# A change to a kernel

A Trainium2 kernel in raw Bass. Each change is traced through the code before it is run; then its result is given, and at the end why.

## The inputs

From the reference program:

~~~python
D_MODEL = 1024
BATCH = 1
SEQ = 512
DEPTH = 2
MLA_HEADS = 4
QK_NOPE_DIM = 128
QK_ROPE_DIM = 64
QK_HEAD_DIM = QK_NOPE_DIM + QK_ROPE_DIM
V_HEAD_DIM = 128
Q_LORA_RANK = 256
KV_LORA_RANK = 128
ROPE_THETA = 10000.0
SB_HEADS = 4
SB_HEAD_DIM = 128
D_FF = 2816
CONV_WIDTH = 3
BLOCK_Q = 128
SUB = 16
N_SUB = BLOCK_Q // SUB
EPS = 1e-6
N_MOD = 6
MLA_WIDTH = MLA_HEADS * V_HEAD_DIM
SB_WIDTH = SB_HEADS * SB_HEAD_DIM
IN_SPLITS = (Q_LORA_RANK, KV_LORA_RANK, QK_ROPE_DIM, SB_WIDTH, SB_WIDTH, SB_WIDTH, D_MODEL, D_MODEL)
D_IN = sum(IN_SPLITS)
IN_SPLIT_POINTS = [sum(IN_SPLITS[:i + 1]) for i in range(len(IN_SPLITS) - 1)]
CTX_LEN = 256
GRID_W = 64
N_MIXERS = 2
N_HEADS = 16
N_KV_HEADS = 4
HEAD_DIM = D_MODEL // N_HEADS
KV_GROUP = N_HEADS // N_KV_HEADS
ROPE_PAIRS_PER_AXIS = HEAD_DIM // 4
Q_BLOCK = 128
CONV_WIDTH_2 = 31
CONV_PAD = CONV_WIDTH_2 // 2
D_FF_2 = (((8 * D_MODEL + 2) // 3 + 255) // 256) * 256
N_CONV_LAYERS = (DEPTH + N_MIXERS - 1) // N_MIXERS
def setup_inputs(seed=0):
    out = dict(first_inputs(seed))
    for name, value in second_inputs(seed + 1).items():
        if name != "x":
            out[name + "_2"] = value
    return out
def setup_inputs(seed=0):
    import zlib
    import numpy as np
    out = dict(_drawn_inputs(seed))
    spreads = {}
    factors = {'g_norm1': 8.0,
     'b_in': 6.863,
     'g_q_lat': 8.0,
     'g_kv_lat': 8.0,
     'g_q_head': 8.0,
     'g_k_head': 8.0,
     'g_norm2': 6.708,
     'b_conv': 6.88,
     'conv_b_pw1_2': 64.0,
     'conv_b_dw_2': 200.0,
     'conv_ln_g_2': 23.632,
     'conv_ln_b_2': 64.0,
     'conv_b_pw2_2': 64.0,
     'attn_q_g_2': 64.0,
     'attn_k_g_2': 64.0,
     'ctx_2': 4.085,
     'c_ctx_2': 4.177,
     'b_mod_2': 8.0,
     'norm_g_2': 6.834,
     'conv_w_pw1_2': 2.775,
     'conv_w_dw_2': 2.767,
     'attn_wq_2': 2.731,
     'attn_wk_2': 2.722}
    for name, (base, spread) in spreads.items():
        noise = np.random.default_rng([zlib.crc32(name.encode()), seed]).standard_normal(out[name].shape)
        drawn = base * np.exp(spread * noise) if base else spread * noise
        out[name] = __import__('jax').numpy.asarray(drawn.astype(out[name].dtype))
    for name, factor in factors.items():
        out[name] = (out[name] * factor).astype(out[name].dtype)
    return out
~~~

## The kernel

This version passes the check below. Parts that the changes do not touch are left out, as marked.

~~~python
import math
import numpy as np
import concourse.bass as bass
from concourse import mybir
ALU = mybir.AluOpType
ACT = mybir.ActivationFunctionType
AX = mybir.AxisListType
F32 = mybir.dt.float32
F32R = mybir.dt.float32r
I32 = mybir.dt.int32
P = 128
EPS = 1e-6
# ... lines 13 to 18 stand in the diff
        self.at = {}
        self.raised = {}
        self.sems = {}
        self.banks = {}
        self.squares, self.square_free = [], {}
        self.h_reader, self.h_before = [None], {}
        self.tmp_slot = {}
    def mark(self, name, *event, by=1):
        self.raised[name] = self.raised.get(name, 0) + by
        assert (name, event) not in self.at, (name, event)
        self.at[name, event] = self.raised[name]
        return self.sems[name], by
    def ready(self, name, *event):
        if self.known is None:
            return self.sems[name], self.at.get((name, event), 1)
        return self.sems[name], self.known[name, event]
def constants(theta, rope_half, seq, grid_w, pairs):
# ... lines 36 to 56 left out
    where = np.where((pair < pairs)[:, None], (t // grid_w)[None, :], (t % grid_w)[None, :]).astype(np.float32)
# ... lines 58 to 60 left out
def write(nc, a, out, tally):
    mark, ready = tally.mark, tally.ready
    _, SEQ, D = a["x"].shape
    CTX = a["ctx_2"].shape[1]
    DEPTH = a["w_in"].shape[0]
    KD = D // P
    QL = a["g_q_lat"].shape[1] // P
    HEADS, NOPE, ROPE = 4, 128, 64
    FF = a["w_down"].shape[1]
    FC = FF // P
    FH = FC // 2
    PARTS = ((0, 6), (6, FH))
    QT = SEQ // P
# ... lines 74 to 80 stand in the diff
    table, CST, turn = constants(10000.0, ROPE // 2, SEQ, 64, HD // 4)
    cst_dram = nc.inline_tensor(table)
    turn_dram = nc.inline_tensor(turn)
    def sb(name, shape, dt=F32):
        return nc.alloc_sbuf_tensor(name, [P, *shape], dt)
    cst = sb("cst", [table.shape[1]])
    BOTH = SEQ + CTX
# ... lines 88 to 94 stand in the diff
        vec_rows.append((row, n, src, dup))
    def rows_of(ap):
        return ap.rearrange("(n p) -> n p", p=P)
    for l in range(DEPTH):
        vector(("b_mod", 1, l), rows_of(a["b_ada"][l]), 6 * KD)
# ... lines 100 to 124 left out
    def vec(name, i=0, n=1):
        c = vec_at[name] + i
        return vcols[:, c:c + n]
    def const(name, lo=0, n=None):
        c, w = CST[name]
        return cst[:, c + lo:c + (w if n is None else lo + n)]
# ... lines 131 to 137 left out
    hl_base = nc.sbuf_base
    Hl = sb("Hl", [KD, SEQ], F32R)
    RAW, WS, TM = 3, 3, 3
# ... lines 141 to 144 left out
    SQ = [sb(f"sq{i}", [SEQ]) for i in range(2)]
    TB = [sb(f"tmp{i}", [SEQ]) for i in range(TM)]
    tmp_base = nc.sbuf_base - TM * SEQ * 4
# ... lines 148 to 196 left out
    acc_at = [at(f"mod_acc{i}", 56 + 8 * i, [MOD_COLS]) for i in range(2)]
    MOD_ACC = {(1, 1, 0): acc_at[0], (1, 1, 1): acc_at[1], (1, 1, 2): acc_at[0], (2, 1, 1): acc_at[1], (2, 1, 2): acc_at[1]}
    ACC_BEFORE = {(1, 1, 2): (1, 1, 0), (2, 1, 1): (1, 1, 1), (2, 1, 2): (2, 1, 1)}
    Y = at("Y", 64, [KD, SEQ])
    SPAN = SEQ + PAD + CTX
# ... lines 202 to 208 stand in the diff
    U = [at(f"U{i}", 3.25 * i, [SPAN + 2 * PAD]) for i in range(2)]
    CV = at("CV", 6.5, [KD, SPAN])
# ... lines 211 to 216 stand in the diff
    vt_c = [at(f"vt_c{i}", 16 + i, [CTX]) for i in range(2)]
    KT = (SEQ + CTX) // P
    q_parts = at("q_parts", 0, [2 * KD, SEQ], F32R)
    k_hi, k_lo = at("k_hi", 32, [KVH, SEQ + CTX], F32R), at("k_lo", 44, [KVH, SEQ + CTX], F32R)
    v_parts = at("v_parts", 56, [KT, KVH, 3, HD], F32R)
    heads_in = [at(f"heads_in{i}", 74 + 2 * i, [SEQ]) for i in range(3)] + [spare]
    p2 = [nc.alloc_sbuf_tensor_at(f"p2{i}", [P, SEQ + CTX], F32, offset=int(hl_base + 8 * KB + 3 * KB * i)) for i in range(2)]
# ... lines 224 to 242 left out
    for row, n, src, dup in vec_rows:
        while n:
# ... lines 245 to 252 left out
            row, n = row + k, n - k
    for n in (["bank_full%d" % b for b in range(8)] + ["bank_free%d" % b for b in range(8)]
              + ["raw_in%d" % r for r in range(RAW)]
              + ["w0_in%d" % i for i in range(KD)] + SIGNALS):
        tally.sems[n] = nc.alloc_semaphore(n)
# ... lines 258 to 260 left out
    def full(job):
        return ready("bank_full%d" % bank_of[job], *job)
    def free(job):
        return tally.sems["bank_free%d" % bank_of[job]], use_of[job]
    def fill(job):
        return mark("bank_full%d" % bank_of[job], *job)
    def empty(job):
        return tally.sems["bank_free%d" % bank_of[job]], 1
    def bank(job, n=SEQ):
        if n > SEQ:
            return banks2(job, n)
        return PS[:, bank_of[job], 0:n]
# ... lines 273 to 296 left out
        return key[0] in BLOCK_1_SLABS or key[0:2] == ("dn", 1)
    def low_ready(key):
        return ready("w_low_pool" if by_pool(key) else "w_low", key)
    block_cm = nc.Block()
    block = block_cm.__enter__()
# ... lines 302 to 308 stand in the diff
            if ring in ("work", "pair"):
                size = 2 if ring == "pair" else 1
                b = turn_of["work"]
                b += b % size
                b %= 6
                turn_of["work"] = (b + size) % 6
            else:
                b, size = {"stat": 6, "mod": 7}[ring], 1
            begin_at(job, b, size)
# ... lines 318 to 338 left out
        def gemm(job, w, xh, xl, n, cols=slice(0, P), start=True, stop=True, each=None):
# ... lines 340 to 353 left out
        def both(job, w, i, cols, x, c, first, last, streams="xc"):
# ... lines 355 to 359 left out
        def linear_both(job, src, c_tag, kind="split"):
# ... lines 361 to 368 left out
        def linear_pair_both(tag, *two):
            c_tag = (*tag[:-1], "c")
            hc = h_of(c_tag)
            tally.h_before[tag] = tally.h_before[c_tag] = tally.h_reader[0]
            ws = []
            for job, src, kind in two:
                begin(job, "pair")
                ws.append(slab(job, k_p(src), KD, src.shape[1], kind))
            tally.h_reader[0] = two[1][0]
            for s, t in (("x", tag), ("c", c_tag)):
                for i in range(KD):
                    pe.wait_ge(*ready("h_low", t, i))
                    for (job, _, _), w in zip(two, ws):
                        mm = both(job, w, i, slice(0, P), (Hh[:, i, :], Hl[:, i, :]), (hc[0][:, i, :], hc[1][:, i, :]),
                                  i == 0, i == KD - 1, s)
                        if s == "c" and i == KD - 1:
                            mm.then_inc(*fill(job))
                            release[job] = full(job)
        def linear_trio_both(tag, *three_jobs):
            c_tag = (*tag[:-1], "c")
            hc = h_of(c_tag)
            tally.h_before[tag] = tally.h_before[c_tag] = tally.h_reader[0]
            ws = []
            def take(job, src, kind):
                begin(job, "pair")
                ws.append((job, slab(job, k_p(src), KD, src.shape[1], kind)))
            def products(job, w, i, s):
                return both(job, w, i, slice(0, P), (Hh[:, i, :], Hl[:, i, :]), (hc[0][:, i, :], hc[1][:, i, :]),
                            i == 0, i == KD - 1, s)
            take(*three_jobs[0])
            take(*three_jobs[1])
            for i in range(KD):
                pe.wait_ge(*ready("h_low", tag, i))
                for job, w in ws:
                    products(job, w, i, "x")
            take(*three_jobs[2])
            for i in range(KD):
                products(*ws[2], i, "x")
            for n, (job, w) in enumerate(ws):
                for i in range(KD):
                    if n == 0:
                        pe.wait_ge(*ready("h_low", c_tag, i))
                    mm = products(job, w, i, "c")
                mm.then_inc(*fill(job))
                release[job] = full(job)
            tally.h_reader[0] = ws[2][0]
        def linear_pair(tag, n, *two):
# ... lines 416 to 421 left out
            for i in range(KD):
                pe.wait_ge(*ready("h_low", tag, i))
# ... lines 424 to 431 left out
        def stat(job, parts, n, matrix="ones"):
            for ev, lo, hi, first, final in parts:
                if first:
                    begin(job, "stat" if stream(job) == "x" else "mod")
                pe.wait_ge(*ready("squares", ev))
                i = len(tally.squares) % 2
                tally.squares.append(ev)
                mm = pe.matmul(bank(job, n), const(matrix)[lo:hi, :], SQ[i][lo:hi, 0:n], start=first, stop=final,
                               skip_group_check=True)
# ... lines 441 to 443 left out
                else:
                    mm.then_inc(*mark("squares_used", ev))
                    tally.square_free[ev] = lambda ev=ev: ready("squares_used", ev)
        def token_stat(job, part, n, first, final):
            for t in range(n // P):
                mm = pe.matmul(PS[:, bank_of[job], t:t + 1], part[:, t * P:(t + 1) * P], const("ones", 0, 1),
                               start=first and t == 0, stop=final, skip_group_check=True)
            return mm
        def token_rows(*tags, fill_in=(1, 2), own_banks=False):
            keep_warm(fill_in[0])
            for tag in tags:
                job, s = ("r", tag), stream(("ss", tag))
                begin(job, ("stat" if s == "x" else "mod") if own_banks else "work")
                pe.wait_ge(*ready("stat_r", tag))
                for t in range(NS[s] // P):
                    mm = pe.transpose(bank(job)[:, t * P:(t + 1) * P], TOKENS[s][3][:, t:t + 1].broadcast_to([P, P]),
                                      const("ident"))
                mm.then_inc(*fill(job))
            keep_warm(fill_in[1])
        def summed_stat(tag, c, n):
            job, ev = ("ss", tag), (tag, c)
            if c > 0:
                i = len(tally.squares) % 2
                tally.squares.append(ev)
                tally.square_free[ev] = lambda: ready("sums", ev)
            if c == KD - 1:
                begin(job, "stat" if stream(job) == "x" else "mod")
                pe.wait_ge(*ready("sums", (tag, c - 1)))
                token_stat(job, STATS[stream(job)][0], n, True, False)
# ... lines 473 to 478 stand in the diff
            else:
                stat(("ss", tag), [((tag, c), 0, P, c == 0, c == KD - 1)], n)
            if c == KD - 1 and tag in WARM_AFTER:
                keep_warm(WARM_AFTER[tag])
        def norm_stats(tag, c):
            for s in ("x", "c"):
                one = (tag[0], (*tag[1][:-1], s)) if tag[0] == "post" else (*tag[:-1], s)
# ... lines 486 to 491 stand in the diff
                pe.wait_ge(*free(holder[b]))
            holder[b] = None
            for _ in range(count):
                pe.matmul(PS[:, b, :], const("ident"), cst[:, 0:512], start=True, stop=True)
        queue, pace = [], [0, 1]
# ... lines 497 to 516 left out
        def mod_total(block_of):
# ... lines 518 to 520 left out
            for j in range(4):
                mm = pe.matmul(PS[32 * j:32 * j + 1, bank_of[job], :], const("ones", 0, 1),
                               MOD_ACC[block_of][:, 512 * j:512 * (j + 1)], start=True, stop=True,
                               skip_group_check=True)
# ... lines 525 to 533 left out
        def mod_turn(block_of):
            job = ("mod_t", *block_of)
            begin(job)
            pe.wait_ge(*free(("mod", *block_of)))
# ... lines 538 to 540 left out
        def mods():
            pace[0] += 1
            if queue and (pace[0] % pace[1] == 0 or queue[0][0] in ("total", "turn")):
                what, block_of, r = queue.pop(0)
                if what == "rows":
                    pe.wait_ge(*ready("mod_w_in", block_of, r))
                    mm = mod_rows(block_of, r, mod_w)
                    if r == KD - 1:
                        mm.then_inc(*fill(("mod", *block_of)))
# ... lines 550 to 577 left out
        def last_turns(j):
            tag = ("post", ("ffn", 1, "x"))
            job, ev = ("ss", tag), (tag, j)
# ... lines 581 to 590 left out
            if j == KD - 1:
                begin(job, "stat")
                pe.wait_ge(*ready("sums", (tag, j - 1)))
                pe.wait_ge(*ready("squares", ev))
# ... lines 595 to 640 left out
        def down(name, w_src, half, n, stat_tag, after=None):
# ... lines 642 to 644 left out
            for j in range(KD):
                job = (*name, half, j)
                begin(job)
                for p, (lo, hi) in enumerate(PARTS):
# ... lines 649 to 653 left out
                    if p == 0:
                        mm.then_inc(*mark("w_used", key))
# ... lines 656 to 669 left out
        def conv_both():
            for j in range(KD):
                w = {x: a["conv_w_pw1_2"][0, :, c0 + j * P:c0 + (j + 1) * P] for x, c0 in (("a", 0), ("g", D))}
                if j == 0:
                    third = a["conv_w_pw1_2"][0, :, P:2 * P]
                    linear_trio_both(("n", 0, "x"), *((("pw1" + x, "x", j), w[x], "split") for x in "ag"),
                                     (("pw1a", "x", 1), third, "split"))
                else:
# ... lines 678 to 701 stand in the diff
            token_rows(*(("post", ("conv", s)) for s in "xc"), fill_in=(1, 4))
# ... lines 703 to 709 stand in the diff
                for q in range(first, QUADS):
# ... lines 711 to 717 stand in the diff
            for c in range(KD):
                norm_stat(tag, c, n)
        def attention_inputs():
            tag, c_tag = ("n", 1, "x"), ("n", 1, "c")
            wk = lambda p: a["attn_wk_2"][0, :, p * P:(p + 1) * P]
            linear_pair_both(tag, *((("k2", "x", p), wk(p), "split") for p in range(2)))
            jobs = attention_jobs
            head_stat(jobs[0])
            for i in range(2, len(jobs) + 1):
                if i < len(jobs):
                    name, _, g = job = jobs[i]
# ... lines 729 to 740 left out
        def head_stat(one):
            name, _, g = one
# ... lines 743 to 746 left out
            pe.matmul(bank(job), const("swap_pair"), head_in(one)[:, :], start=True, stop=True).then_inc(*fill(job))
# ... lines 748 to 768 left out
        def up_latents(l):
# ... lines 770 to 788 left out
            for pair in range(2):
# ... lines 790 to 796 left out
                for h in range(2):
                    job = ("qn", l, 2 * pair + h)
                    begin(job)
                    gemm(job, w, ql_h, ql_l, SEQ, slice(h * P, (h + 1) * P)).then_inc(*fill(job))
                job = ("qr", l, pair)
                begin(job)
                gemm(job, w, ql_h, ql_l, SEQ, slice(2 * P, 3 * P)).then_inc(*fill(job))
                release[key] = full(job)
        def stick_scores(l, h):
            for job, kbs in zip([("z", l, h, i) for i in range(3)], ((0,), (1, 3), (2,))):
# ... lines 807 to 809 left out
                for kb in kbs:
# ... lines 811 to 813 left out
                    mm = pe.matmul(o, k_sb[:, h, kb * P:(kb + 1) * P], q_sb[:, h, kb * P:], start=True, stop=True,
                                   skip_group_check=True)
# ... lines 816 to 839 left out
        def stick_breaking(l):
# ... lines 841 to 852 left out
            def y(h):
# ... lines 854 to 858 left out
                for kb in range(QT):
                    mm = pe.matmul(bank(job)[:, kb * P:SEQ], v_sb[:, kb, h * P:(h + 1) * P],
                                   tl[h % 2][:, off[kb]:off[kb] + SEQ - kb * P], start=kb == 0, stop=kb == QT - 1,
                                   skip_group_check=True)
# ... lines 863 to 944 left out
        def gqa_attend():
            tiles = [(h, i) for h in range(G_HEADS) for i in range(QT)]
            def scores(n, h, i):
# ... lines 948 to 954 left out
                for k in (k_hi, k_lo):
                    pe.matmul(PS[:, b, :], q, k[:, g, 0:SEQ], start=k is k_hi, stop=k is k_lo, skip_group_check=True)
                    mm = pe.matmul(PS[:, b + 1, 0:CTX], q, k[:, g, SEQ:], start=k is k_hi, stop=k is k_lo,
                                   skip_group_check=True)
# ... lines 959 to 1066 left out
    def first_slab(tag):
        return {"n1": ("kv", tag[1]), "n2": ("up", tag[1], 0, 0), "f": ("up1", *tag[1:], 0), "ln": ("pw2", tag[1], 0),
                "n": (("pw1a", "k2")[tag[1]] if tag[0] == "n" else "", tag[-1], 0)}[tag[0]]
# ... lines 1070 to 1073 left out
    def halves(slab, src, dst):
        _, _, k, w, kind = slab
# ... lines 1076 to 1080 left out
    def _(dve):
# ... lines 1082 to 1087 left out
        sr, newton = {"x": None, "c": None}, {"x": None, "c": None}
        tmp_free, tmp_n = {}, {"one": 0, "both": 0}
        def after(inst, name, *event):
            inst.then_inc(*mark(name, *event))
            return tally.sems[name], tally.at[name, event]
# ... lines 1093 to 1095 left out
        def ahead(key):
            for k, i in slabs_ahead(key, done):
                mod_work(done[0])
                if by_pool(k):
                    continue
                src, high = halves(slab_of[k], raw[number[k] % RAW], Wh[i])
                _, low = halves(slab_of[k], raw[number[k] % RAW], Wl[i])
                dve.wait_ge(*ready("w_high", k))
                dve.tensor_tensor(low, src, high.bitcast(F32), ALU.subtract).then_inc(*mark("w_low", k))
        def mod_work(slab_n):
            while mod_events and mod_events[0][2] <= slab_n:
                what, block_of, _, r = mod_events.pop(0)
# ... lines 1108 to 1111 left out
        def mod_sum(block_of, r):
# ... lines 1113 to 1119 left out
            else:
                dve.wait_ge(*ready("mod_sum", block_of, r - 1))
                one = dve.scalar_tensor_tensor(acc, mod_w[:, :], c, acc, ALU.mult, ALU.add)
# ... lines 1123 to 1143 left out
        def tmp(event, ring="one"):
# ... lines 1145 to 1150 left out
        def rstd(job, n, count):
            s = stream(job)
            tag, by_token = job[1], job[1] in BY_TOKEN
            v, y, t, r = (TOKENS if by_token else STATS)[s]
            n = n // P if by_token else n
            sums_over[job] = count, newton[s]
            dve.wait_ge(*ready("stat_ln", job))
            if newton[s]:
                dve.wait_ge(*newton[s])
            dve.tensor_scalar(v[:, 0:n], bank(job, n), 1.0 / count, EPS, ALU.mult, ALU.add).then_inc(*empty(job))
            dve.wait_ge(*free(job))
            dve.wait_ge(*ready("stat_y", job))
            done_ = own(dve.tensor_tensor(t[:, 0:n], y[:, 0:n], y[:, 0:n], ALU.mult))
            dve.wait_ge(*done_)
            done_ = own(dve.scalar_tensor_tensor(t[:, 0:n], v[:, 0:n], -0.5, t[:, 0:n], ALU.mult, ALU.mult))
            dve.wait_ge(*done_)
            if sr[s] and not by_token:
                dve.wait_ge(*sr[s])
            root_ = dve.scalar_tensor_tensor(r[:, 0:n], t[:, 0:n], 1.5, y[:, 0:n], ALU.add, ALU.mult)
            done_ = after(root_, "stat_r", tag) if by_token else own(root_)
            dve.wait_ge(*done_)
            newton[s] = done_
        def sum_squares(tag, c):
            if 0 < c < KD - 1:
                s, ev = stream(("ss", tag)), (tag, c)
# ... lines 1176 to 1181 left out
        def scaled(o, x, g, n, rows=slice(0, P), s="x", r=None):
            return dve.scalar_tensor_tensor(o, x, g, STATS[s][3][rows, 0:n] if r is None else r, ALU.mult, ALU.mult)
        def norm_to_h(tag, n, g, sh, gains=None, ring="one", rooted=False):
# ... lines 1185 to 1199 left out
            for c in range(KD):
                slot[c], o = tmp(("h", tag, c), ring)
                one = scaled(o[:, 0:n], XS[s][:, c, 0:n], g(c), n, s=s, r=bank(("r", tag), n) if by_token else None)
                if by_token:
                    one.then_inc(*(empty(("r", tag)) if c == KD - 1 else mark("h_pre", tag, c)))
# ... lines 1205 to 1209 left out
        def norms_to_h(kind, l, ring="both"):
# ... lines 1211 to 1232 left out
        def post_norm(tag, n, src, gg, ring="one"):
            s = tag[-1]
            row, prev = ("r", ("post", tag)), None
            dve.wait_ge(*full(row))
            x = XS[s]
            def add(c, i, t):
# ... lines 1239 to 1241 left out
            for c in range(KD):
# ... lines 1243 to 1246 left out
                else:
                    t.then_inc(*empty(row))
# ... lines 1249 to 1258 left out
        def conv_both():
# ... lines 1260 to 1266 left out
            dve.wait_ge(*ready("pads", 1))
            def gate(j):
# ... lines 1269 to 1273 left out
                if j >= 2:
                    dve.wait_ge(*ready("shifted", j - 2, 3, 3))
                dve.scalar_tensor_tensor(u[:, PAD:PAD + SEQ], bank(a_), b, SL[j % 2][:, 0:SEQ], ALU.add, ALU.mult)
                dve.scalar_tensor_tensor(u[:, C_AT + PAD:C_AT + PAD + CTX], bank(a_, BOTH)[:, SEQ:], b, SL[j % 2][:, SEQ:],
                                         ALU.add, ALU.mult).then_inc(*empty(a_))
                dve.wait_ge(*free(a_))
            def add_pe_taps(j, own_taps):
# ... lines 1281 to 1286 stand in the diff
                i, odd = tmp(("conv", j), "both")
                accs = [CV[:, j, :], odd[:, :]]
                t = [own(dve.tensor_scalar(accs[0], u[:, 0:SPAN], vec("w_dw", j), vec("b_dw", j), ALU.mult, ALU.add)),
                     own(dve.tensor_scalar(accs[1], u[:, 1:1 + SPAN], vec("w_dw", KD + j), None, ALU.mult))]
# ... lines 1291 to 1296 stand in the diff
                    t[tap % 2] = own(dve.scalar_tensor_tensor(accs[tap % 2], u[:, tap:tap + SPAN], vec("w_dw", tap * KD + j),
                                                              accs[tap % 2], ALU.mult, ALU.add))
                dve.wait_ge(*t[0])
                dve.wait_ge(*t[1])
                own_taps = tmp_free[i] = own(dve.tensor_tensor(accs[0], accs[0], accs[1], ALU.add))
# ... lines 1302 to 1304 left out
            where = {"x": slice(0, SEQ), "c": slice(C_AT, SPAN)}
            for s in ("x", "c"):
                job, n = ("mean", s), NS[s]
                dve.wait_ge(*full(job))
                for c in range(KD):
                    ins = dve.scalar_tensor_tensor(CV[:, c, where[s]], bank(job, n), -1.0 / D, CV[:, c, where[s]],
# ... lines 1311 to 1323 stand in the diff
            for j in range(KD):
                ahead(("pw2", "x", j))
                for s in ("x", "c"):
                    sum_squares(("post", ("conv", s)), j - 1)
            post_norms(("conv",), 0, 8)
# ... lines 1329 to 1334 left out
        def ffn_both():
            norms_to_h("f", 0)
            for lo, hi in F_GROUPS:
                for f in range(lo, hi):
# ... lines 1339 to 1344 left out
                    dve.tensor_tensor(o[:, 0:BOTH], SL[f % 2][:, :], bank(u3, BOTH), ALU.mult).then_inc(*empty(u3))
                    dve.wait_ge(*ready("g_high", "both", f))
                    low_of(gb_l[:, f - lo, :], gb_h[:, f - lo, :], i, BOTH, "g_low", "both", f)
                for j in range(KD):
# ... lines 1349 to 1354 left out
                    if lo > 0:
                        dve.wait_ge(*full(job))
                        dve.wait_ge(*free(("dn_both", 0, j)))
                        dve.tensor_tensor(YB[:, j, :], YB[:, j, :], bank(job, BOTH), ALU.add).then_inc(*empty(job))
            post_norms(("ffn", 0), 0, 9)
        def ffn_2(l, s):
# ... lines 1361 to 1363 left out
            for half in range(2):
                for f in range(half * FH, (half + 1) * FH):
# ... lines 1366 to 1371 left out
                    dve.tensor_tensor(o[:, 0:n], sl[f % 2][:, 0:n], bank(u3, n), ALU.mult).then_inc(*empty(u3))
                    dve.wait_ge(*ready("g_high", *name, f))
                    low_of(g_l[:, f % FH, 0:n], g_h[:, f % FH, 0:n], i, n, "g_low", *name, f)
                for j in range(KD):
# ... lines 1376 to 1378 left out
                    if half == 1:
# ... lines 1380 to 1382 left out
                        dve.tensor_tensor(Y[:, j, 0:n], Y[:, j, 0:n], bank(job, n), ALU.add).then_inc(*empty(job))
# ... lines 1384 to 1386 left out
        def y_to_tokens(j):
            job = ("yt", j)
            dve.wait_ge(*full(job))
            dve.tensor_copy(YT[:, :, j * P:(j + 1) * P], bank(job).rearrange("p (t c) -> p t c", c=P)).then_inc(*empty(job))
        def last_norm():
# ... lines 1392 to 1394 left out
            dve.wait_ge(*ready("stat_ln", job))
            dve.tensor_scalar(v, PS[:, bank_of[job], 0:QT], 1.0 / D, EPS, ALU.mult, ALU.add).then_inc(*empty(job))
            y_to_tokens(KD - 1)
            dve.wait_ge(*free(job))
            dve.wait_ge(*ready("stat_y", job))
# ... lines 1400 to 1425 left out
        def attention_inputs():
# ... lines 1427 to 1430 left out
            for i in range(len(jobs) + 2):
                if i < len(jobs):
                    ahead(jobs[i])
                if 1 <= i <= len(jobs):
# ... lines 1435 to 1437 left out
                    else:
                        name, _, g = jobs[i - 1]
# ... lines 1440 to 1455 left out
        def low_parts(job):
            name, _, g = job
# ... lines 1458 to 1544 left out
        for l in range(DEPTH):
# ... lines 1546 to 1682 left out
            for half in range(2):
                for f in range(half * FH, (half + 1) * FH):
                    ups = [("up", l, s, f) for s in range(2)]
                    tok = [None, None]
                    for tap in (1, 0):
                        for s in range(2):
# ... lines 1689 to 1693 left out
                            lag = 2 - tap
# ... lines 1695 to 1769 left out
    def _(act):
# ... lines 1771 to 1778 left out
        def ahead(key):
            for k, i in slabs_ahead(key, done):
                n = number[k]
                src, high = halves(slab_of[k], raw[n % RAW], Wh[i])
                act.wait_ge(*ready("raw_in%d" % (n % RAW), k))
                if done[0] >= WS:
                    act.wait_ge(*release[keys[done[0] - WS]])
                act.activation(high, src, ACT.Copy).then_inc(*mark("w_high", k))
        table_set = [None]
        def ln_and_exp():
            if table_set[0] != LN_AND_EXP:
                act.preload_act_table_set(LN_AND_EXP)
                table_set[0] = LN_AND_EXP
# ... lines 1792 to 1794 left out
        def evict(job, o, n, func=ACT.Copy, bias=None, scale=1.0):
# ... lines 1796 to 1799 left out
            act.activation(o, bank(job, n), func, scale=scale, **kw).then_inc(*empty(job))
        def square(event, src, n, rows=slice(0, P), bias=0.0):
            if event[1] == KD - 2 and ("ss", event[0]) in sums_over:
                ln_and_exp()
            if event[0] in SUMMED and event[1] == 0:
# ... lines 1805 to 1807 left out
                act.activation(STATS[stream(job)][0][:, 0:n], src, ACT.Square, bias=bias).then_inc(*mark("squares", event))
# ... lines 1809 to 1811 left out
            if i >= 2:
                act.wait_ge(*tally.square_free[tally.squares[i - 2]]())
            act.activation(SQ[i % 2][rows, 0:n], src, ACT.Square, bias=bias).then_inc(*mark("squares", event))
            sq_n[0] += 1
        def root(job, n):
            count, newton = sums_over[job]
            by_token = job[1] in BY_TOKEN
            y = (TOKENS if by_token else STATS)[stream(job)][1]
            n = n // P if by_token else n
            ln_and_exp()
            act.wait_ge(*full(job))
            if newton:
                act.wait_ge(*newton)
            act.activation(y[:, 0:n], bank(job, n), ACT.Ln, scale=1.0 / count, bias=const("eps"))\
               .then_inc(*mark("stat_ln", job))
            act.wait_ge(*ready("stat_ln", job))
            act.activation(y[:, 0:n], y[:, 0:n], ACT.Exp, scale=-0.5).then_inc(*mark("stat_y", job))
# ... lines 1829 to 1833 left out
        def norm_to_h(tag, n, sh, between=None):
# ... lines 1835 to 1837 left out
            if tally.h_before.get(tag):
                act.wait_ge(*full(tally.h_before[tag]))
# ... lines 1840 to 1842 left out
        def norm_highs(tag, n, sh):
            for c in range(KD):
                act.wait_ge(*(free(("r", tag)) if tag in BY_TOKEN and c == KD - 1 else ready("h_pre", tag, c)))
                act.activation(h_of(tag)[0][:, c, 0:n], tb(("h", tag, c))[:, 0:n], ACT.Identity, bias=sh(c))\
                   .then_inc(*mark("h_high", tag, c))
# ... lines 1848 to 1856 left out
        def conv_both():
# ... lines 1858 to 1861 left out
            if tally.h_before.get(x):
                act.wait_ge(*full(tally.h_before[x]))
            norm_highs(x, SEQ, lambda j: col(2, 0, "x", 0, j))
            norm_highs(c, CTX, lambda j: col(2, 0, "c", 0, j))
            for j in range(KD):
                ahead(("pw1a", "x", j))
                ahead(("pw1g", "x", j))
# ... lines 1869 to 1886 stand in the diff
            for j in range(KD):
                job = ("pw2", "x", j)
                ahead(job)
                act.wait_ge(*full(job))
                for x, lo, hi in (("x", 0, SEQ), ("c", SEQ, BOTH)):
                    square((("post", ("conv", x)), j), bank(job, BOTH)[:, lo:hi], hi - lo, bias=vec("b_pw2", j))
                evict(job, YB[:, j, :], BOTH, ACT.Identity, vec("b_pw2", j))
# ... lines 1894 to 1925 left out
        def ffn_2(l, s):
# ... lines 1927 to 1957 left out
            act.activation(y, PS[:, bank_of[job], 0:QT], ACT.Ln, scale=1.0 / D, bias=const("eps")).then_inc(*mark("stat_ln", job))
            act.wait_ge(*ready("stat_ln", job))
            act.activation(y, y, ACT.Exp, scale=-0.5).then_inc(*mark("stat_y", job))
        def attention_inputs():
            norms_to_h("n", 1, lambda c: ready("x_new", ("ffn", 0, "c"), c))
            jobs = attention_jobs
            for i in range(len(jobs) + 2):
# ... lines 1965 to 1967 left out
                if i < len(jobs):
                    name, _, c = job = jobs[i]
# ... lines 1970 to 1998 left out
        def high_parts(job):
            name, _, g = job
# ... lines 2001 to 2231 left out
    def _(pool):
        for i, (o, src) in enumerate(pieces[1]):
            pool.dma_start(o, src).then_inc(*mark("vec_in_rest", *([i] if i + 1 < len(pieces[1]) else []), by=16))
        for d, one in enumerate(slabs):
# ... lines 2236 to 2238 left out
            _, low = halves(one, raw[d % RAW], Wl[d % WS])
            pool.wait_ge(*ready("w_high", one[0]))
            pool.tensor_tensor(low, src, high.bitcast(F32), ALU.subtract).then_inc(*mark("w_low_pool", one[0]))
        w_dw = vec("w_dw", 0, TAPS * KD).rearrange("p (t j) -> p t j", j=KD)
        pool.wait_ge(*ready("w_low_pool", slabs[d - 1][0]))
# ... lines 2244 to 2249 left out
        pool.wait_ge(*full(("dn", 1, DEPTH - 1, "x", 1, KD - 1)))
        for i in range(2):
            pool.memset(U[i][:, :], 0.0).then_inc(*mark("pads", i))
        for j in range(KD):
            if j >= 2:
                pool.wait_ge(*full(("taps", j - 2)))
# ... lines 2256 to 2261 left out
        pool.wait_ge(*ready("x_new", ("ffn", 0, "x"), KD - 1))
        pool.wait_ge(*ready("head_scaled", "k2", "c", KVH // 2 - 1))
        pool.wait_ge(*free(("turned", "v2", "c", 1)))
        for e in range(2):
# ... lines 2266 to 2269 left out
            for d in range(2):
                low = pool.tensor_tensor(k_lo[d * HD:(d + 1) * HD, e::2, SEQ:], src, k_hi[at_e, e::2, SEQ:].bitcast(F32),
# ... lines 2272 to 2286 left out
    def _(sp):
        def load_x(s):
            for t in range(NS[s] // P):
                last = t == NS[s] // P - 1
                sp.dma_start(xin[s][:, t, :], (a["x"] if s == "x" else a["ctx_2"])[0, t * P:(t + 1) * P, :])\
                  .then_inc(*mark("x_in", s, *([] if last else [t]), by=16))
        cv_in = lambda o, v: (o, v.rearrange("(p t) -> p t", t=KD))
        sp.dma_start(cst[:, :], cst_dram[:, :]).then_inc(*mark("const_in", by=16))
        loads = [cv_in(cvec[2][:, 0, :], a["c_2"][0]), cv_in(cvec[2][:, 1, :], a["c_ctx_2"]),
                 cv_in(cvec[1][:, 0, :], a["c"][0])]
        for i, (o, src) in enumerate(loads):
            sp.dma_start(o, src).then_inc(*mark("c_in", *([] if i == 2 else [i]), by=16))
        sp.dma_start(pos_i[:, :], a["positions"][0:1, :].broadcast_to([P, SEQ])).then_inc(*mark("pos_in", by=16))
        load_x("x")
        def load_slab(n, src, k, w, key):
            o = raw[n % RAW][:, 0:k * w].rearrange("p (k c) -> p k c", k=k)
            for lo, hi, piece in src:
                last = [] if hi == w else [lo]
                sp.dma_start(o[:, :, lo:hi], piece).then_inc(*mark("raw_in%d" % (n % RAW), key, *last, by=16))
        for r in range(KD):
            if r == KD - 1:
                for n, (key, src, k, w, _) in enumerate(slabs[0:2]):
                    load_slab(n, src, k, w, key)
            sp.dma_start(w0[r][:, :], a["w_ada"][0, :, 0:FIRST].rearrange("(p t) c -> p t c", t=KD)[:, r, :])\
# ... lines 2311 to 2316 stand in the diff
            for g in range(4):
                for i in range(4):
                    sp.dma_start(UQ[32 * i:32 * i + 32, g, 0:w],
                                 U[j % 2][32 * g:32 * g + 32, pe_from(j) + i:pe_from(j) + i + w])\
                      .then_inc(*mark("shifted", j, g, i, by=16))
        number = {s[0]: i for i, s in enumerate(slabs)}
        before = None
        for n, (key, src, k, w, kind) in enumerate(slabs):
            while mod_units and n >= (before[2] + 5 if before else 4):
                block_of, r, _ = unit = mod_units.pop(0)
                if before:
                    if before[0] in MOD_ACC:
                        sp.wait_ge(*ready("mod_sum", *before[0:2]))
                    elif before[1] == KD - 1:
                        sp.wait_ge(*full(("mod", *before[0])))
                    else:
                        sp.wait_ge(*ready("mod_w_used", *before[0:2]))
# ... lines 2334 to 2336 left out
                sp.dma_start(mod_w[:, :], w_mod.rearrange("(p t) c -> p t c", t=KD)[:, r, :])\
                  .then_inc(*mark("mod_w_in", block_of, r, by=16))
            if key == ("up", DEPTH - 1, 1, 3):
                sp.wait_ge(*full(("wo", DEPTH - 1, KD - 1)))
                load_x("c")
            if key == ("up", DEPTH - 1, 0, 0):
                sp.wait_ge(*ready("rotated", ("swap", "q", DEPTH - 1, 1)))
                sp.dma_start(turnC[:, :], turn_dram[:, 0:SEQ]).then_inc(*mark("turn_in", 0, by=16))
                sp.dma_start(turnS[:, :], turn_dram[:, SEQ:2 * SEQ]).then_inc(*mark("turn_in", by=16))
# ... lines 2346 to 2348 left out
            if n >= RAW:
                sp.wait_ge(*low_ready(slabs[n - RAW][0]))
            if n >= 2:
                load_slab(n, src, k, w, key)
        for t in range(QT):
            sp.wait_ge(*ready("out_rows", t))
            sp.dma_start(out[0, t * P:(t + 1) * P, :], XT[:, t, :]).then_inc(*mark("stored", t, by=16))
        sp.wait_ge(*ready("stored", QT - 1))
# ... lines 2357 to 2363 stand in the diff
merged_low head_scaled high_parts low_parts ctx_parts v_high pt2_high neg_max2 p2_scaled sum_inverse pt2_used query_gain y2_high y2_other y2_low y_gained out_rows stored dve_chain act_chain""".split()
NAMES = ("x c positions w_ada b_ada g_norm1 w_in b_in g_q_lat w_uq g_kv_lat w_ukv g_q_head g_k_head w_branch_mla "
         "w_branch_sb w_out g_norm2 w_up w_conv b_conv w_down c_2 ctx_2 c_ctx_2 w_mod_2 b_mod_2 norm_g_2 "
         "conv_w_pw1_2 conv_b_pw1_2 conv_w_dw_2 conv_b_dw_2 conv_ln_g_2 conv_ln_b_2 conv_w_pw2_2 conv_b_pw2_2 "
         "attn_wq_2 attn_wk_2 attn_wv_2 attn_wo_2 attn_q_g_2 attn_k_g_2 ffn_w1_2 ffn_w3_2 ffn_w2_2").split()
def kernel(**inputs):
# ... lines 2370 to 2373 left out
    for _ in range(2):
# ... lines 2375 to 2378 left out
        tally = Tally(known)
# ... lines 2380 to 2383 left out
~~~

## The check

Each version is built for the chip and then run in the instruction-level simulator with its race detector on. The run must end, and the outputs must be finite and agree with the reference within bounds. A version can fail by a data race, a semaphore race, a deadlock, NaN or inf, wrong values, a read of memory that it has not written, or a refusal by the build. The simulator fills memory that was never written with NaN and refuses most reads of bytes that still belong to an earlier tile. The race detector takes semaphore waits and drains, with what follows from them, as order. Queue order serves between TensorE's matmuls and transposes, except in the row-tile case below; on another engine it does not order a compute instruction's write after an earlier compute instruction's read, whatever the distance. It also counts as data races, when nothing orders them, two engines on one PSUM bank and 32-partition quadrant, reads included; two matmuls from different row tiles of one tiling mode into one bank and quadrant; and two Pool instructions in which different Q7 cores both read or both write the same 16 partitions, the cores being counted from each operand's start partition. A wait on an engine's compute instruction covers its earlier compute instructions. Most reads of SBUF or PSUM bytes last written under another tensor's name are refused, padding included.

## Change 1, to the kernel above

~~~diff
--- before.py
+++ after.py
@@ -13,6 +13,7 @@
 MASKED = -1e30
 MAGIC = 12582912.0
 LN_AND_EXP = "natural_log_exp_and_others"
+SILU = "silu_and_others"
 class Tally:
     def __init__(self, known):
         self.known = known
@@ -74,7 +75,7 @@
     KVH, HD = 4, 64
     G_HEADS = a["attn_wq_2"].shape[2] // HD
     TAPS = a["conv_w_dw_2"].shape[1]
-    QUADS = 4
+    QUADS = 5
     PAD = TAPS // 2
     CUTS = np.cumsum([0, 256, 128, 64, 512, 512, 512, D, D]).tolist()
     C_QL, C_KV, C_KR, C_Q, C_K, C_V, C_GM, C_GS, _ = CUTS
@@ -88,7 +89,7 @@
     cvec = {1: sb("cvec1", [1, KD]), 2: sb("cvec2", [2, KD])}
     cact = {1: sb("cact1", [KD, 1]), 2: sb("cact2", [KD, 2])}
     MOD = {(b, l): sb(f"mod{b}_{l}", [6 * KD, b]) for b in (1, 2) for l in range(DEPTH)}
-    DER = {(b, l): sb(f"der{b}_{l}", [4 * KD, b]) for b in (1, 2) for l in range(DEPTH)}
+    DER = {(b, l): sb(f"der{b}_{l}", [2 * b * KD, b]) for b in (1, 2) for l in range(DEPTH)}
     vec_at, vec_rows = {}, []
     def vector(name, src, n, dup=False):
         row = vec_at[name] = sum(r[1] for r in vec_rows)
@@ -202,7 +203,7 @@
     C_AT = SEQ + PAD
     PE_FIRST = TAPS - 4 * QUADS
     def pe_from(j):
-        return PE_FIRST
+        return PE_FIRST if j == KD - 1 else PE_FIRST + 4
     JT = [nc.alloc_sbuf_tensor_at(f"both_tmp{i}", [P, SPAN], F32, offset=int(kc_base + 3136 * i)) for i in range(TM)]
     TMP = {**{("one", i): x for i, x in enumerate(TB)}, **{("both", i): x for i, x in enumerate(JT)}}
     SL = [nc.alloc_sbuf_tensor_at(f"both_gate{i}", [P, BOTH], F32, offset=int(tmp_base + 4 * BOTH * i)) for i in range(2)]
@@ -211,6 +212,8 @@
     UQ_W = SPAN + 4 * (QUADS - 1)
     UQ = at("UQ", 31, [4, UQ_W])
     WQ = [at(f"WQ{i}", 44 + 3 * i, [QUADS, 4, 32]) for i in range(2)]
+    UQ_LAST = nc.alloc_sbuf_tensor_at("UQ_last", [P, 4, UQ_W], F32, offset=int(hl_base - 4 * KD * SEQ))
+    CV_SUM = nc.alloc_sbuf_tensor_at("CV_sum", [P, SPAN], F32, offset=int(tmp_base - 12 * SEQ * 2))
     F_GROUPS = [(max(0, hi - 4), hi) for hi in range(FC - 4 * (FC // 4), FC + 1, 4) if hi > 0]
     gb_h, gb_l = at("gb_h", 0, [4, BOTH], F32R), at("gb_l", 12, [4, BOTH], F32R)
     YB = at("YB", 24, [KD, BOTH])
@@ -302,7 +305,10 @@
     NS = {"x": SEQ, "c": CTX}
     SUMMED = ([("n2", l) for l in range(DEPTH)] + [("n1", 1), ("n", 0, "x"), ("n", 0, "c"), ("post", ("att", "x")), ("post", ("ffn", 1, "x"))]
               + [("post", (*y, x)) for y in (("conv",), ("ffn", 0)) for x in "xc"])
-    BY_TOKEN = [t for t in SUMMED if t != ("post", ("ffn", 1, "x"))]
+    BY_TOKEN = [t for t in SUMMED if t != ("post", ("ffn", 1, "x"))] + [("ln", "x"), ("ln", "c")]
+    def late_copy(g, i):
+        lo, w = pe_from(KD - 1) + i, SPAN + TAPS - 4 - pe_from(KD - 1)
+        return UQ_LAST[32 * i:32 * i + 32, g, 0:w], U[(KD - 1) % 2][32 * g:32 * g + 32, lo:lo + w]
     @block.tensor
     def _(pe):
         def begin(job, ring="work"):
@@ -473,6 +479,20 @@
                 pe.wait_ge(*ready("squares", ev))
                 token_stat(job, SQ[i], n, False, True).then_inc(*fill(job))
                 tally.square_free[ev] = lambda: full(job)
+        def chunk_stat(tag, c):
+            job, ev = ("ss", tag), (tag, c)
+            if c == 0:
+                begin(job)
+            pe.wait_ge(*ready("squares", ev))
+            i = len(tally.squares) % 2
+            tally.squares.append(ev)
+            mm = token_stat(job, SQ[i], NS[tag[-1]], c == 0, c == KD - 1)
+            if c == KD - 1:
+                mm.then_inc(*fill(job))
+                tally.square_free[ev] = lambda: full(job)
+            else:
+                mm.then_inc(*mark("squares_used", ev))
+                tally.square_free[ev] = lambda: ready("squares_used", ev)
         def norm_stat(tag, c, n):
             if tag in SUMMED:
                 summed_stat(tag, c, n)
@@ -486,6 +506,8 @@
                 norm_stat(one, c, NS[s])
         WARM_AFTER = {("n1", 0): WARM, ("ln", "c"): 4, ("f", 0, "c"): 4, ("n", 1, "c"): 4, ("f", 1, "x"): WARM}
         def keep_warm(count=WARM):
+            if count == 0:
+                return
             b = turn_of["work"]
             turn_of["work"] = (b + 1) % 6
             if holder.get(b):
@@ -678,24 +700,25 @@
                     for x in "ag"[j == 1:]:
                         linear_both(("pw1" + x, "x", j), w[x], ("n", 0, "c"))
                     quad_taps(j - 1)
-            for c in range(KD):
-                if c == KD - 1:
-                    quad_taps(c)
-                for s, ring in (("x", "stat"), ("c", "mod")):
-                    if c == 0:
-                        begin(("mean", s), ring)
-                    pe.wait_ge(*free(("taps", c)))
-                    at_s = slice(0, SEQ) if s == "x" else slice(C_AT, SPAN)
-                    mm = pe.matmul(bank(("mean", s), NS[s]), const("ones"), CV[:, c, at_s], start=c == 0, stop=c == KD - 1,
-                                   skip_group_check=True)
-                    if c == KD - 1:
-                        mm.then_inc(*fill(("mean", s)))
+            quad_taps(KD - 1)
+            at_s = {"x": slice(0, SEQ), "c": slice(C_AT, SPAN)}
+            pe.wait_ge(*ready("chunks_added"))
+            for s, ring in (("x", "stat"), ("c", "mod")):
+                begin(("mean", s), ring)
+                pe.matmul(bank(("mean", s), NS[s]), const("ones"), CV_SUM[:, at_s[s]], start=True, stop=False,
+                          skip_group_check=True)
+            pe.wait_ge(*free(("taps", KD - 1)))
             for s in ("x", "c"):
-                pre(("ln", s), NS[s])
+                pe.matmul(bank(("mean", s), NS[s]), const("ones"), CV[:, KD - 1, at_s[s]], start=False, stop=True,
+                          skip_group_check=True).then_inc(*fill(("mean", s)))
+            for s in ("x", "c"):
+                for c in range(KD):
+                    chunk_stat(("ln", s), c)
+            token_rows(("ln", "x"), ("ln", "c"), fill_in=(0, 3), own_banks=True)
             pw2 = lambda j: a["conv_w_pw2_2"][0, :, j * P:(j + 1) * P]
-            linear_pair_both(("ln", "x"), *((("pw2", "x", j), pw2(j), "split") for j in range(2)))
+            linear_trio_both(("ln", "x"), *((("pw2", "x", j), pw2(j), "split") for j in range(3)))
             for j in range(1, KD):
-                if j > 1:
+                if j > 2:
                     linear_both(("pw2", "x", j), pw2(j), ("ln", "c"))
                 norm_stats(("post", ("conv", "x")), j - 1)
             norm_stats(("post", ("conv", "x")), KD - 1)
@@ -703,7 +726,9 @@
         def quad_taps(j):
             job = ("taps", j)
             begin(job, "pair")
-            pe.wait_ge(*ready("shifted", j, 3, 3))
+            pe.wait_ge(*ready("shifted", j, *((3, 3) if j < KD - 1 else (1, 3))))
+            if j == KD - 1:
+                pe.wait_ge(*ready("shifted_too", 3, 3))
             pe.wait_ge(*ready("tap_weights", j))
             b, first = bank_of[job], (pe_from(j) - PE_FIRST) // 4
             for at_s, o in ((slice(0, SEQ), PS[:, b, :]), (slice(C_AT, SPAN), PS[:, b + 1, PAD:PAD + CTX])):
@@ -711,7 +736,7 @@
                     lag = 4 * (q - first)
                     for g in range(4):
                         mm = pe.matmul(o[32 * g:32 * g + 32, :], WQ[j % 2][:, q, g, :],
-                                       UQ[:, g, at_s.start + lag:at_s.stop + lag], start=q == first, stop=q == QUADS - 1,
+                                       (UQ if j < KD - 1 else UQ_LAST)[:, g, at_s.start + lag:at_s.stop + lag], start=q == first, stop=q == QUADS - 1,
                                        skip_group_check=True)
             mm.then_inc(*fill(job))
         def pre(tag, n):
@@ -1281,6 +1306,12 @@
                 dve.wait_ge(*own_taps)
                 dve.wait_ge(*full(("taps", j)))
                 dve.tensor_tensor(CV[:, j, :], CV[:, j, :], bank(("taps", j), SPAN), ALU.add).then_inc(*empty(("taps", j)))
+            def add_chunk(j):
+                dve.wait_ge(*free(("taps", j)))
+                if j > 1:
+                    dve.wait_ge(*ready("chunks_added", j - 1))
+                dve.tensor_tensor(CV_SUM[:, :], CV[:, 0, :] if j == 1 else CV_SUM[:, :], CV[:, j, :], ALU.add)\
+                   .then_inc(*mark("chunks_added", *([j] if j < KD - 2 else [])))
             gate(0)
             for j in range(KD):
                 u = U[j % 2]
@@ -1291,6 +1322,8 @@
                 for tap in range(2, pe_from(j)):
                     if tap == 5 and j > 0:
                         add_pe_taps(j - 1, own_taps)
+                    if tap == 7 and j > 1:
+                        add_chunk(j - 1)
                     if tap in (4, 8) and j + 1 < KD:
                         ahead(("pw1a" if tap == 4 else "pw1g", "x", j + 1))
                     dve.wait_ge(*t[tap % 2])
@@ -1311,13 +1344,19 @@
                                                    ALU.mult, ALU.add)
                     ins.then_inc(*(empty(job) if c == KD - 1 else mark("centred", s, c)))
             for s in ("x", "c"):
+                rstd(("ss", ("ln", s)), NS[s], D)
+            for s in ("x", "c"):
+                if s == "c":
+                    ahead(first_slab(("ln", "x")))
                 tag, n, slot = ("ln", s), NS[s], {}
                 high, lo = h_of(tag)
-                rstd(("ss", tag), n, D)
+                row = ("r", tag)
+                dve.wait_ge(*full(row))
                 for c in range(KD + 1):
                     if c < KD:
                         slot[c], o = tmp((tag, c), "both")
-                        sr[s] = after(scaled(o[:, 0:n], CV[:, c, where[s]], vec("ln_g", c), n, s=s), "ln_pre", tag, c)
+                        one = scaled(o[:, 0:n], CV[:, c, where[s]], vec("ln_g", c), n, r=bank(row, n))
+                        one.then_inc(*(empty(row) if c == KD - 1 else mark("ln_pre", tag, c)))
                     if c > 0:
                         dve.wait_ge(*ready("h_high", tag, c - 1))
                         low_of(lo[:, c - 1, 0:n], high[:, c - 1, 0:n], slot[c - 1], n, "h_low", tag, c - 1)
@@ -1869,18 +1908,26 @@
                 if j >= 2:
                     act.wait_ge(*free(("pw1a", "x", j - 2)))
                 evict(("pw1g", "x", j), SL[j % 2][:, :], BOTH, ACT.Sigmoid, vec("b_pw1", KD + j))
+            act.wait_ge(*free(("pw1a", "x", KD - 1)))
+            for g in (2, 3):
+                for i in range(4):
+                    act.dma_start(*late_copy(g, i)).then_inc(*mark("shifted_too", g, i, by=16))
+            ln_and_exp()
+            ahead(first_slab(("ln", "x")))
             where = {"x": slice(0, SEQ), "c": slice(C_AT, SPAN)}
             for s in ("x", "c"):
                 for c in range(KD):
                     act.wait_ge(*(free(("mean", s)) if c == KD - 1 else ready("centred", s, c)))
                     square((("ln", s), c), CV[:, c, where[s]], NS[s])
-            for s in ("x", "c"):
-                root(("ss", ("ln", s)), NS[s])
-            ahead(first_slab(("ln", "x")))
+                    if (s, c) == ("c", 0):
+                        root(("ss", ("ln", "x")), SEQ)
+            root(("ss", ("ln", "c")), CTX)
+            act.preload_act_table_set(SILU)
+            table_set[0] = SILU
             act.wait_ge(*full(tally.h_before["ln", "x"]) if tally.h_before.get(("ln", "x")) else full(("pw1g", "x", KD - 1)))
             for s in ("x", "c"):
                 for c in range(KD):
-                    act.wait_ge(*ready("ln_pre", ("ln", s), c))
+                    act.wait_ge(*(free(("r", ("ln", s))) if c == KD - 1 else ready("ln_pre", ("ln", s), c)))
                     o = tb((("ln", s), c))[:, 0:NS[s]]
                     act.wait_ge(*own(silu(o, o, bias=vec("ln_b", c))))
                     act.activation(h_of(("ln", s))[0][:, c, :], o, ACT.Copy).then_inc(*mark("h_high", ("ln", s), c))
@@ -2311,6 +2358,11 @@
               .then_inc(*mark("w0_in%d" % r, by=16))
         def shifted_copies(j):
             sp.wait_ge(*free(("pw1a", "x", j)))
+            if j == KD - 1:
+                for g in range(2):
+                    for i in range(4):
+                        sp.dma_start(*late_copy(g, i)).then_inc(*mark("shifted", j, g, i, by=16))
+                return
             if j >= 1:
                 sp.wait_ge(*full(("taps", j - 1)))
             w = SPAN + TAPS - 4 - pe_from(j)
@@ -2357,7 +2409,7 @@
     block_cm.__exit__(None, None, None)
 BLOCK_1_SLABS = set("kv kr ql q ukv uq k v gm gs bm bs wo up".split())
 SIGNALS = """const_in vec_in vec_in_rest mod_w_in mod_w_used mod_sum c_in pos_in x_in turn_in c_act angle sines
-w_high w_low w_low_pool w_used squares squares_used sums stat_ln stat_y h_pre h_high h_low x_new pads
+w_high w_low w_low_pool w_used squares squares_used sums stat_ln stat_y h_pre h_high h_low x_new pads chunks_added shifted_too
 shifted tap_weights tap_cols centred ln_pre stat_r
 g_high g_low hidden gate conv_last rotated kr_scaled qr_scaled kv_scaled kv_high kv_low ql_scaled ql_high
 ql_low minus_abs log_part log_terms stick_w ysb_high neg_max p_scaled pt_used ym_high merged merged_high
~~~

### Trace

1. The diff, hunk by hunk:
- `SILU` name added.
- `QUADS` 4 to 5.
- `DER` becomes `2 * b * KD` columns.
- `pe_from(j)` differs for the last chunk.
- `UQ_LAST` and `CV_SUM` overlay existing space.
- `BY_TOKEN` gains the two `ln` tags; `late_copy` is new.
- PE: `chunk_stat`, an early return in `keep_warm`, means from `CV_SUM` plus chunk 7, `token_rows` in banks 6 and 7, a trio for `pw2`; `quad_taps` waits on `shifted` and `shifted_too`.
- DVE: `add_chunk`, token `rstd`, `scaled` from a PSUM row.
- ACT: eight late DMAs, `root` and table loads moved.
- SP: for j = 7, eight copies and a return.
- Two semaphores added.

2. Shapes. TAPS = 31, PAD = 15, SPAN = 783. `PE_FIRST` = 31 - 20 = 11. For j < 7 `pe_from` is 15, `first` = 1, quads 1..4, lags 0..12. For j = 7 it is 11, `first` = 0, quads 0..4, lags 0..16. Widths `SPAN + TAPS - 4 - pe_from` are 795 and 799. The last source column is 15 + 3 + 795 = 813 or 11 + 3 + 799 = 813, and `U` has 783 + 30 = 813. `UQ` is 4 * 799 * 4 = 12784 bytes from 31 KB, so it ends below 44 KB. `WQ` is 5 * 4 * 32 * 4 = 2560 bytes, inside its 3 KB spacing. The context read ends at 783 + 16 = 799. All fits.

3. `UQ_LAST` takes 12784 of the 16384 bytes before `hl_base`. Presumably that is `Hh`; the allocation is left out. Could the copies overwrite `Hh` while pw1 still reads it? SP and ACT both wait for `free(("pw1a", "x", 7))`. That increment stands on the second gate write, which reads `SL` from `evict(("pw1g", "x", 7), ...)`, which waits for pw1g 7 to be full. PE issues pw1a before pw1g and its matmuls complete in program order. The readers are finished. The later `Hh` writes follow `ln_pre`, hence the means, hence `free(("taps", 7))`.

4. `CV_SUM` sits at `tmp_base - 12288`, below the two `SQ` tiles; the owner of those bytes is left out. Its writes: tap 7 with j = 2 adds chunks 0 and 1; a middle trip, j = 4, adds chunk 3 after `chunks_added` 2; j = 7 still reaches tap 7 because its range is 2..10, and adds chunk 6. That last one is marked without an index, which is the event PE names. PE then adds chunk 7 after `free(("taps", 7))`. All eight chunks enter each mean once.

5. `chunk_stat`: only t = 0 of c = 0 has start, clearing the bank's bits; columns 1..3 then overwrite and later chunks add, as the Trainium skill describes for PSUM bits. `SQ` slots alternate x0..x7, c0..c7 on PE and ACT alike. ACT calls `root` for x after square (c, 0), which needs only the free of x6; (c, 1) needs `full` of the x sum. No cycle there.

6. Row banks: `mean` x and c hold banks 6 and 7, freed by the last centring. `token_rows` takes them only after that free. DVE waits `full(row)`, and its last `scaled` raises `empty(row)`, which ACT awaits for c = 7. `scaled` has one PSUM tensor input, legal on VectorE.

7. Does the `pw2` trio starve? Three pairs use all six work banks. PE needs slab pw2 2 before it fills pw2 0, while ACT stops at `act.wait_ge(*full(job))` for pw2 0 after `ahead` of that key. So the look-ahead must reach two slabs. The body of `slabs_ahead` is left out; the pw1 trio proves a reach of one only. Left open.

8. SP at the end of the convolution. For j = 1..6 `shifted_copies` executes `sp.wait_ge(*full(("taps", j - 1)))`, and taps j - 1 are filled only after PE has passed its wait on `shifted` for j - 1. So that wait protected `UQ` and also kept one group of increments on `shifted` at a time. The new branch for j = 7 returns before it. `UQ` no longer needs the protection, since the data goes to `UQ_LAST`. Does the semaphore?

9. Values: each group j = 0..6 makes 16 DMAs of 16, or 256. `quad_taps(6)` waits for `shifted` >= 7 * 256 = 1792. Group 7 on SP adds 8 * 16 = 128 more on the same semaphore. Before group 6 there are 1536. If six group 6 DMAs had not landed and six group 7 ones had, the count would already be 1792, and PE would read `UQ` before it was complete.

10. Does something else order group 7 after PE's wait for group 6? SP's printed wait is `free(("pw1a", "x", 7))`, from `gate(7)`. That gate waits for `ready("shifted", 5, 3, 3)`, not 6. PE's order at j = 7 is pw1a 7, pw1g 7, then `quad_taps(6)`, so the gate's operands precede PE's wait. The three work pairs rotate as pw1a 6, pw1g 6, taps 5, pw1a 7, pw1g 7, taps 6, so neither pw1 job depends on taps 6. DVE first waits for `full(("taps", 6))` in `add_pe_taps(6)`, at j = 7, tap 5. `gate(7)` supplies the `u` of that same trip and so comes before it. SP's slab waits name low parts; the DVE code printed for j = 7 makes none after that wait.

11. Does DMA order on the SP queue help? Group 6 was issued first, but the Trainium skill's DMA page says completion is not FIFO per issuing engine, and that two DMAs in flight on one semaphore can satisfy a wait early. The kernel elsewhere keeps in-flight loads apart: `raw_in0..2`, `w0_in0..7`, and here `shifted_too` for the ACT copies. The SP half of group 7 received no such semaphore. In time group 6 probably lands long before, so values may come out right, but no wait establishes that.

12. The final wait for group 7 is a total of 1792 + 128, which all DMAs must meet; `shifted_too` likewise needs 128 from its own eight. Those are sound. The unsound one is the wait at 1792.

13. Ranking: the certain finding on the printed lines is the unordered increments of group 7 against PE's wait for group 6. The slab look-ahead and the unseen owners of the overlays remain possibilities only. A data race on `UQ` would follow from the same cause, but the increment against the wait is the direct form. Forecast: a semaphore race on `shifted`.

Verdict before the run: it fails with a semaphore race (chance of passing: 20 in 100).

### Result

The version failed with a semaphore race.

~~~text
SemaphoreRace: SP (I-28107) increments semaphore 156:shifted from 1792 to 1808 and is not ordered after PE (I-8742)'s wait for it >= 1792, which can be met by SP (I-28086) (incremented it to 1552), SP (I-28087) (incremented it to 1568), SP (I-28088) (incremented it to 1584), SP (I-28089) (incremented it to 1600), SP (I-28090) (incremented it to 1616), SP (I-28091) (incremented it to 1632), SP (I-28092) (incremented it to 1648), SP (I-28093) (incremented it to 1664), SP (I-28094) (incremented it to 1680), SP (I-28095) (incremented it to 1696), SP (I-28096) (incremented it to 1712), SP (I-28097) (incremented it to 1728), SP (I-28098) (incremented it to 1744), SP (I-28099) (incremented it to 1760), SP (I-28100) (incremented it to 1776), SP (I-28101) (incremented it to 1792) and also by SP (I-28087) (incremented it to 1568), SP (I-28088) (incremented it to 1584), SP (I-28089) (incremented it
~~~

## Trying a fix

Step 9 found this fault: SP's I-28107, taking `shifted` from 1792 to 1808, is the first copy of group 7, and PE's I-8742 is the wait of `quad_taps(6)`. The printed message is cut. A separate semaphore for SP's late copies keeps SP from waiting on taps 6.

~~~diff
--- before.py
+++ after.py
@@ -727,6 +727,8 @@
             job = ("taps", j)
             begin(job, "pair")
-            pe.wait_ge(*ready("shifted", j, *((3, 3) if j < KD - 1 else (1, 3))))
-            if j == KD - 1:
+            if j < KD - 1:
+                pe.wait_ge(*ready("shifted", j, 3, 3))
+            else:
+                pe.wait_ge(*ready("shifted_last", 1, 3))
                 pe.wait_ge(*ready("shifted_too", 3, 3))
             pe.wait_ge(*ready("tap_weights", j))
@@ -2362,5 +2364,5 @@
                 for g in range(2):
                     for i in range(4):
-                        sp.dma_start(*late_copy(g, i)).then_inc(*mark("shifted", j, g, i, by=16))
+                        sp.dma_start(*late_copy(g, i)).then_inc(*mark("shifted_last", g, i, by=16))
                 return
             if j >= 1:
@@ -2410,5 +2412,5 @@
 BLOCK_1_SLABS = set("kv kr ql q ukv uq k v gm gs bm bs wo up".split())
 SIGNALS = """const_in vec_in vec_in_rest mod_w_in mod_w_used mod_sum c_in pos_in x_in turn_in c_act angle sines
-w_high w_low w_low_pool w_used squares squares_used sums stat_ln stat_y h_pre h_high h_low x_new pads chunks_added shifted_too
+w_high w_low w_low_pool w_used squares squares_used sums stat_ln stat_y h_pre h_high h_low x_new pads chunks_added shifted_too shifted_last
 shifted tap_weights tap_cols centred ln_pre stat_r
 g_high g_low hidden gate conv_last rotated kr_scaled qr_scaled kv_scaled kv_high kv_low ql_scaled ql_high
~~~

`shifted` now ends at 1792, so nothing follows PE's wait for group 6. `shifted_last` reaches 128 from eight copies, and PE waits for all of them, as it does on `shifted_too`. One more semaphore is needed; the failing one had number 156, so room is likely. The larger risk is a fault hidden so far: the `pw2` trio needs a look-ahead of two slabs, and the owners of the overlaid bytes are not printed. Chance of passing: 80 in 100.

The patched version passed the check.

The run confirms that the separate count `shifted_last` removes the semaphore race and that no other fault shows in the check; the patched version was not run on a chip. The patch cures the fault. SP still does not wait for `full(("taps", 6))`, so the overlap that the change set out to gain is kept, and the price is one more semaphore. That I-28107 and I-8742 are those two lines is read from the counts.

## Why change 1 failed

The rule is that of semaphore counts: an increment that a wait for at least a count did not count is safe when it is ordered after the wait, or after the increments that the wait counted. SP's late copies were ordered after neither.

Before the change, `sp.wait_ge(*full(("taps", j - 1)))` also ran for j = 7 and supplied the first of these orders.

A chip is exposed too: by the Trainium skill's DMA page, two in-flight DMAs that share a semaphore can pass a wait before the earlier one has landed, so PE could read stale `UQ`. This was not run on a chip.

The trace in hindsight. Steps 8 to 11 decided it, and they hold.

Steps 3 and 4 rested on left-out allocations for `Hh` and the bytes below `tmp_base`. Step 10 rested partly on where `gate` and `shifted_copies` are called, which is not printed. Step 11's "probably lands long before" is a guess.

The patched version keeps the `pw2` trio, `UQ_LAST` and `CV_SUM`, so step 7's doubt about the slab look-ahead, and the overlay doubts, are settled for the check. The data race on `UQ` that step 13 names as a second form of the same cause does not show there either.

To carry over. When DMA copies move to a new buffer and skip the wait that guarded the old one, check whether that wait also kept their increments behind an earlier group's wait on the shared semaphore; a new buffer does not separate the counts.
